# A change to a kernel

A Trainium2 kernel in raw Bass. Each change is traced through the code before it is run; then its result is given, and at the end why.

## The inputs

From the reference program:

~~~python
D_MODEL = 2048
BATCH = 1
SEQ = 512
DEPTH = 1
PLE_DIM = 256
D_CONV = D_MODEL // 2
CONV_K = 3
D_REC = D_MODEL // 2
HG_HEAD_DIM = 128
HG_HEADS = D_REC // HG_HEAD_DIM
HG_VDIM = D_REC // HG_HEADS
CHUNK = 64
EPS = 1e-6
LB_FLOOR = 1e-30
IN_SPLITS = [D_CONV, D_CONV, D_CONV, D_CONV,
             D_REC, D_REC, D_REC, D_REC,
             D_MODEL, D_MODEL]
IN_COLS = sum(IN_SPLITS)
ATTN_WIDTH = D_MODEL // 2
HEAD_DIM_ATTN = 128
N_HEADS_ATTN = ATTN_WIDTH // HEAD_DIM_ATTN
DILATION_PATTERNS = ((128, 1), (512, 4), (2048, 16))
RET_WIDTH = D_MODEL // 2
N_HEADS_RET = 4
RET_V_DIM = RET_WIDTH // N_HEADS_RET
RET_QK_DIM = RET_V_DIM // 2
RET_CHUNK = 128
MIX_WIDTH = ATTN_WIDTH + RET_WIDTH
IN_SPLIT_SIZES = (ATTN_WIDTH, ATTN_WIDTH, ATTN_WIDTH, ATTN_WIDTH,
                  N_HEADS_RET * RET_QK_DIM, N_HEADS_RET * RET_QK_DIM, RET_WIDTH, RET_WIDTH)
IN_PROJ_WIDTH = sum(IN_SPLIT_SIZES)
NORM_EPS = 1e-6
MASK_VALUE = -1e30
_drawn_inputs = setup_inputs
def setup_inputs(seed=0):
    out = dict(first_inputs(seed))
    for name, value in second_inputs(seed + 1).items():
        if name != "x":
            out[name + "_2"] = value
    return out
def setup_inputs(seed=0):
    import zlib
    import numpy as np
    out = dict(_drawn_inputs(seed))
    spreads = {}
    factors = {'norm_mix_g': 3.964,
     'hg_norm_g': 8.0,
     'ple_norm_g': 8.0,
     'final_norm_g': 2.703,
     'norm_gain_2': 8.0,
     'b_ada_2': 3.572,
     'final_gain_2': 2.844}
    for name, (base, spread) in spreads.items():
        noise = np.random.default_rng([zlib.crc32(name.encode()), seed]).standard_normal(out[name].shape)
        drawn = base * np.exp(spread * noise) if base else spread * noise
        out[name] = __import__('jax').numpy.asarray(drawn.astype(out[name].dtype))
    for name, factor in factors.items():
        out[name] = (out[name] * factor).astype(out[name].dtype)
    return out
~~~

## The kernel

This version passes the check below. Parts that the changes do not touch are left out, as marked.

~~~python
from collections import deque
import numpy as np
import concourse.bass as bass
from concourse import mybir
F32 = mybir.dt.float32
F32R = mybir.dt.float32r
F16 = mybir.dt.float16
U16 = mybir.dt.uint16
ALU = mybir.AluOpType
ACT = mybir.ActivationFunctionType
S = 512
D = 2048
EPS = 1e-6
# ... lines 14 to 28 left out
NVEC = _at
class Signal:
    def __init__(self, nc, name, by=1):
        self.sem, self.by, self.n, self.at = nc.alloc_semaphore(name), by, 0, {}
    def step(self, *events):
        self.n += self.by
        for e in events:
            assert e not in self.at, e
            self.at[e] = self.n
        return self.by
# ... lines 39 to 41 left out
    def wait_ge(self, signal, value):
        if self.met.get(signal, 0) < value:
            self.e.wait_ge(signal.sem, value)
            self.met[signal] = value
# ... lines 46 to 115 left out
    for half in range(2):
        for name, c in (("fl", fl), ("q", q), ("iv", iv), ("cg", cg), ("xa", xa), ("bg", bg), ("za", za)):
            add((name, half), "w_in", 0, 16, c + 512 * half)
    for half in range(2):
# ... lines 120 to 150 left out
HALF = [slice(0, 256), slice(256, 512)]
# ... lines 152 to 162 left out
def build(nc, xT, pT, vec, logits, cst, masks, ident, w_in, w_a, w_b, w_o, w_gate, w_proj,
# ... lines 164 to 166 left out
    T, A, V, G, Y = (Engine(e) for e in (nc.tensor, nc.scalar, nc.vector, nc.gpsimd, nc.sync))
    base = 16512
    def sb(name, shape, dt, at):
        return nc.alloc_sbuf_tensor_at(name, [128] + shape, dt, offset=base + at)
# ... lines 171 to 177 left out
    ONES = ONES_R[:, :].bitcast(F32)
    ONE0 = sb("ONE0", [128], F32, 73728 + 10 * 2048)
    IDN = sb("IDN", [128], F32, C0 + 512)
    MASK = sb("MASK", [8, 128], U16, C0 + 1024)
    VV = sb("V", [NVEC], F32, C0 + 3072)
    MOD = sb("MOD", [48], F32, C0 + 3072 + 4 * NVEC)
    SM = sb("SM", [96], F32, C0 + 3264 + 4 * NVEC)
    LOGI = sb("LOGI", [8], F32, C0 + 3648 + 4 * NVEC)
    W0 = C0 + 3680 + 4 * NVEC
# ... lines 187 to 193 left out
    bank = [nc.alloc_psum_tensor(f"bank{i}", [128, 512], F32) for i in range(8)]
    dense = Signal(nc, "dense_matmuls")
    side = Signal(nc, "side_matmuls")
# ... lines 197 to 201 left out
    ev_d = Signal(nc, "bank_read_by_dve")
# ... lines 203 to 209 left out
    stored = Signal(nc, "out_stored", 16)
# ... lines 211 to 215 left out
    turned = [Signal(nc, f"probabilities_turned{u}", 16) for u in range(2)]
    age = list(range(8))
    held = {b: None for b in range(8)}
    banks = {}
    shared = [False]
    def take(n, low, high):
# ... lines 222 to 228 left out
        banks[key] = b
# ... lines 230 to 234 left out
    def pe_dense(name, xh, xl, ready, swap=False, kmap=None, fed=False, cols=slice(0, 512)):
        nk = NK[name]
        mine = take(4, 0, NDENSE)
        banks[name] = mine
# ... lines 239 to 241 left out
        for k in range(nk):
# ... lines 243 to 250 left out
            for q, i, parts in work:
                kk = kmap[q] if kmap else q
# ... lines 253 to 260 left out
                for j in parts:
# ... lines 262 to 271 left out
                    first, final = q == 0 and j == 0, q == nk - 1 and j == 2
                    ins = nc.tensor.matmul(bank[b][:, cols], l, r[:, cols], start=first, stop=final)
# ... lines 274 to 290 left out
                    nc.scalar.copy(WH[:, 0, 0], RAW[:, 0, 0]).then_inc(hi.sem, hi.step("first"))
# ... lines 292 to 358 left out
    def ones_sum(out, src, event=None, start=True, stop=True):
        ins = nc.tensor.matmul(out[:, :], ONES, src, start=start, stop=stop)
# ... lines 361 to 369 left out
        nc.scalar.activation(y, m, ACT.Ln).then_inc(act.sem, act.step((key, "ln")))
        A.wait_ge(act, (yield act, (key, "ln")))
        nc.scalar.activation(y, y, ACT.Exp, scale=-0.5).then_inc(act.sem, act.step((key, "y")))
# ... lines 373 to 375 left out
    def mean_dve(key, scale, m, eps=EPS):
# ... lines 377 to 399 left out
    LF = sb("LF", [4, 512], F32, W0)
    KK = sb("KK", [4, 512], F32, W0 + 8192)
    Q = sb("Q", [4, 512], F32, W0 + 16384)
    VN = sb("VN", [4, 512], F32, W0 + 24576)
# ... lines 404 to 406 left out
    RR = sb("RR", [512], F32, W0 + 73984)
    EE = sb("EE", [2, 512], F32, W0 + 76032)
    XX = sb("XX", [3, 512], F32, W0 + 80128)
    ZO = sb("ZO", [16, 32], F32, W0 + 91392)
    NO = sb("NO", [4, 4], F32, W0 + 93440)
    AT = sb("AT", [512], F32, W0 + 86272)
    KT = sb("KT", [3, 128], F32, W0 + 88320)
    ST = sb("ST", [3, 128], F32, W0 + 89856)
# ... lines 415 to 417 left out
    ATD = AT[:, :].rearrange("p (c x) -> p c x", x=128)
    CH = [slice(128 * c, 128 * c + 128) for c in range(4)]
# ... lines 420 to 432 left out
                                    ).then_inc(ld["msk"].sem, ld["msk"].step(0))
# ... lines 434 to 529 left out
    def forget_act(half):
# ... lines 531 to 559 left out
        for i in range(4):
            A.wait_ge(act, (yield act, ("f_exp", half, i)))
            nc.scalar.activation(FT[i], FT[i], ACT.Ln, bias=1.0).then_inc(act.sem, act.step(("f_ln", half, i)))
# ... lines 563 to 579 left out
        for i in range(4):
            A.wait_ge(act, (yield act, ("f_uexp", half, i)))
            nc.scalar.activation(FU[i], FU[i], ACT.Ln, bias=1.0
# ... lines 583 to 585 left out
    def forget_dve(half):
# ... lines 587 to 593 left out
        for i in range(4):
            V.wait_ge(dense, (yield dense, (("fl", half), i)))
            src = bank[banks["fl", half][i]][:, :]
            if half:
                nc.vector.tensor_copy(LF[:, i], src).then_inc(ev_d.sem, ev_d.step((("fl", half), i)))
            else:
                nc.vector.tensor_tensor(LF[:, i], src, R0[:, :], ALU.mult
                                        ).then_inc(ev_d.sem, ev_d.step((("fl", half), i)))
# ... lines 602 to 605 left out
        for i in range(4):
            V.wait_ge(act, (yield act, ("f_sig", half, i)))
            nc.vector.tensor_scalar(KK[:, i], KK[:, i], OML[:, c0 + i:c0 + i + 1], None, ALU.mult
                                    ).then_inc(dve.sem, dve.step(("kk", half, i)))
# ... lines 610 to 619 left out
        yield from idle(6)
        for i in range(4):
            V.wait_ge(act, (yield act, ("f_uln", half, i)))
            nc.vector.scalar_tensor_tensor(
# ... lines 624 to 631 stand in the diff
        h = 1 << (lev - 1)
        return t.rearrange("p (n x) -> p n x", x=2 * h)[:, :, h:]
    def hgrn_pe(i, hh):
        half = hh // 4
        kk, q = KK[:, i], Q[:, i]
        def product_bank(levels):
            b, was = special_bank(("prod", hh, levels[0]), dve, ("take", hh, levels[-1]))
            for lev in levels:
                banks["prod", hh, lev] = banks["prod", hh, levels[0]]
            if was:
                T.wait_ge(was[0], (yield was))
            return b
        def tile_product(b, y, at, rows, cols):
# ... lines 645 to 656 stand in the diff
            for n in range(16):
                y = 32 * n % 128
                t = level_rows(lev)[:, 32 * n:32 * n + 32]
                c = slice(at + 16 * n, at + 16 * n + 16)
                ins = nc.tensor.matmul(b[y:y + 32, c].rearrange("p (n x) -> p n x", x=h), t,
                                       late(t, lev), start=True, stop=True, tile_position=(0, y))
            return ins
        def across_tiles(b):
            T.wait_ge(dve, (yield dve, ("xl", hh, 6)))
            x = level_rows(6)
            for n in range(8):
                c, p = n // 2, n % 2
                tile_product(b, 64 * p + 32 * (c % 2), 32 * (c // 2),
                             x[:, 64 * n:64 * n + 32], x[:, 64 * n + 32:64 * n + 64])
        def across_halves(b):
            T.wait_ge(dve, (yield dve, ("xl", hh, 7)))
            x = level_rows(7)
            for n in range(8):
                c, p = n // 2, n % 2
                ins = tile_product(b, 64 * (c % 2) + 32 * p, 64 + 64 * (c // 2),
                                   x[:, 64 * n - 32 * p:64 * n - 32 * p + 32], x[:, 128 * c + 64:128 * c + 128])
            return ins
        def chunk_sums(b):
            for j in range(4):
                T.wait_ge(ev_a, (yield ev_a, (("iv", half), j)))
            T.wait_ge(keys_turned, (yield keys_turned, hh))
            T.wait_ge(keys_turned2, (yield keys_turned2, hh))
            for c in range(3):
                ins = nc.tensor.matmul(b[:, CH[c]], KT[:, c], VN[:, c, 128 * i:128 * i + 128], start=True, stop=True)
# ... lines 686 to 693 stand in the diff
        ins.then_inc(side.sem, side.step(("prod", hh, 3)))
        yield
        yield from idle(3)
        b = yield from product_bank((4, 5))
        yield from within_tiles(4, b, 0)
        yield from within_tiles(5, b, 256)
        b = yield from product_bank((6, 7))
        yield from across_tiles(b)
        ins = yield from across_halves(b)
        ins.then_inc(side.sem, side.step(("prod", hh, 7)))
# ... lines 704 to 712 left out
        T.wait_ge(dve, (yield dve, ("take", hh, 7)))
        T.wait_ge(dve, (yield dve, ("queries", hh)))
        T.wait_ge(dve, (yield dve, ("state", hh, 2)))
        for c in range(4):
            ins = nc.tensor.matmul(b[:, CH[c]], AT[:, CH[c]], VN[:, c, 128 * i:128 * i + 128],
                                   start=True, stop=c == 0)
            if c:
                ins = nc.tensor.matmul(b[:, CH[c]], QUERIES[:, CH[c]], ST[:, c - 1], start=False, stop=True)
            if c == 3:
                ins.then_inc(side.sem, side.step(("av", hh)))
        yield
        yield from idle(3)
# ... lines 725 to 730 stand in the diff
            def vw(t):
                return t.rearrange("p (n x) -> p n x", x=2 * h)
            A.use(LNEXP)
            if lev == 1:
# ... lines 735 to 737 left out
            if lev > 2:
                A.wait_ge(dve, (yield dve, ("xl", hh, lev - 2)))
            elif hh % 4 == 0:
                A.wait_ge(dve, (yield dve, ("lf", half, 3)))
            elif lev == 1:
                A.wait_ge(dve, (yield dve, ("keys", hh - 1)))
            else:
                A.wait_ge(dve, (yield dve, (("hn", hh - 1), "m")))
# ... lines 746 to 754 stand in the diff
        A.wait_ge(dve, (yield dve, ("b", hh, 7)))
        A.wait_ge(dve, (yield dve, ("xl", hh, 6)))
        nc.scalar.activation(EE[:, 0, AFTER_START], lf[:, AFTER_START], ACT.Exp
                             ).then_inc(act.sem, act.step(("up", hh, 8)))
        A.wait_ge(dve, (yield dve, ("xl", hh, 7)))
        nc.scalar.activation(EE[:, 1, BEFORE_END], r[:, BEFORE_END], ACT.Exp
                             ).then_inc(act.sem, act.step(("low", hh, 8)))
        yield from idle(6)
        A.wait_ge(side, (yield side, ("av", hh)))
        nc.scalar.activation(EE[:, 0], bank[banks["av", hh]][:, :], ACT.Square
# ... lines 765 to 770 left out
    def hgrn_dve(i, hh):
        half = hh // 4
        lf, kk, q, r = LF[:, i], KK[:, i], Q[:, i], RR[:, :]
        def take_diagonal():
            b = bank[banks["prod", hh, 0]]
            V.wait_ge(ld["msk"], (yield ld["msk"], 0))
            if hh:
                V.wait_ge(side, (yield side, ("av", hh - 1)))
            else:
                V.wait_ge(pool, (yield pool, "at0"))
            V.wait_ge(side, (yield side, ("prod", hh, 3)))
# ... lines 782 to 790 stand in the diff
            src = bank[banks["prod", hh, lev]][:, at:at + 256].rearrange("p (c n x) -> p c n x", c=4, x=h)
            msk = late(MASK[:, lev], lev).unsqueeze(1).broadcast_to([128, 4, 64 // h, h])
            V.wait_ge(side, (yield side, ("prod", hh, 3 if lev < 4 else 7)))
            V.wait_ge(dve, (yield dve, ("take", hh, lev - 1)))
            nc.vector.copy_predicated(ATD.rearrange("p c (n x) -> p c n x", x=2 * h)[:, :, :, h:], msk, src
                                      ).then_inc(dve.sem, dve.step(("take", hh, lev)))
        def take_across(lev):
            b = bank[banks["prod", hh, lev]]
            V.wait_ge(side, (yield side, ("prod", hh, 7)))
            V.wait_ge(dve, (yield dve, ("take", hh, lev - 1)))
            w = 32 * (lev - 5)
            for odd in range(2):
                for p in range(2):
                    if lev == 6:
                        y, rows, cols, at = 64 * p + 32 * odd, slice(64 * p, 64 * p + 32), 64 * p + 32, 0
                    else:
                        y, rows, cols, at = 64 * odd + 32 * p, slice(32 * p, 32 * p + 32), 64, 64
                    src = b[y:y + 32, at:at + 2 * w].rearrange("p (c t) -> p c t", c=2)
                    dst = ATD[rows, odd::2, cols:cols + w]
                    ins = nc.vector.tensor_copy(dst, src)
# ... lines 811 to 817 stand in the diff
            V.wait_ge(act, (yield act, ("up", hh, lev)))
            V.wait_ge(ev_d, (yield ev_d, (("q", half), i)))
            if lev > 4:
# ... lines 821 to 832 stand in the diff
                                    vw(lf)[:, :, 2 * h - 1:2 * h].broadcast_to([128, n, h]), ALU.add
                                    ).then_inc(dve.sem, dve.step(("rr", hh, lev)))
            V.wait_ge(dve, (yield dve, ("rr", hh, lev)))
            nc.vector.tensor_tensor(vw(lf)[:, :, h:], vw(lf)[:, :, h:],
                                    vw(lf)[:, :, h - 1:h].broadcast_to([128, n, h]), ALU.add
# ... lines 838 to 844 stand in the diff
            yield
        V.wait_ge(act, (yield act, ("low", hh, 8)))
        if hh:
# ... lines 848 to 850 left out
        nc.vector.tensor_tensor(KEYS[:, BEFORE_END], kk[:, BEFORE_END], EE[:, 1, BEFORE_END], ALU.mult
# ... lines 852 to 858 left out
        yield from take_within(4)
        yield from take_within(5)
        yield
        V.wait_ge(act, (yield act, ("up", hh, 8)))
        V.wait_ge(side, (yield side, ("prod", hh, 7)))
        nc.vector.tensor_tensor(QUERIES[:, AFTER_START], q[:, AFTER_START], EE[:, 0, AFTER_START], ALU.mult
# ... lines 865 to 873 left out
        for c in (1, 2):
            end = 128 * c + 127
            V.wait_ge(dve, (yield dve, ("state", hh, c - 1)))
            nc.vector.scalar_tensor_tensor(
                out=ST[:, c], in0=ST[:, c - 1], scalar=EE[:, 0, end:end + 1], in1=b[:, CH[c]],
# ... lines 879 to 882 left out
        nc.vector.tensor_reduce(NO[:, 0], EE[:, 0].rearrange("p (c d) -> p c d", c=4), mybir.AxisListType.X, ALU.add
                                ).then_inc(dve.sem, dve.step((("hn", hh), "sum")))
        V.wait_ge(dve, (yield dve, (("hn", hh), "sum")))
# ... lines 886 to 973 left out
    def split_act(tag, dst, src, made_by, gone=None):
# ... lines 975 to 1058 left out
    BQ = sb("BQ", [512], F32, W0 + 98688)
# ... lines 1060 to 1170 left out
    KR = [sb("KR0", [4, 512], F32R, W0 + 16384), sb("KR1", [4, 512], F32R, W0)]
    VAR = [sb("VR0", [4, 512], F32R, W0 + 24576), sb("VR1", [4, 512], F32R, W0 + 8192)]
    TR = sb("TR", [4, 512], F32R, W0 + 81408)
# ... lines 1174 to 1225 left out
    def three(b, high, low, right_high, right_low, start=True, stop=True):
        nc.tensor.matmul(b, high, right_high, start=start, stop=False)
        nc.tensor.matmul(b, high, right_low, start=False, stop=False)
        return nc.tensor.matmul(b, low, right_high, start=False, stop=stop)
# ... lines 1230 to 1233 left out
    def retention_pe(r, left):
# ... lines 1235 to 1245 left out
        for u in range(2):
# ... lines 1247 to 1250 left out
            for c in range(4):
                T.wait_ge(act, (yield act, ("rph", r, c)))
                T.wait_ge(dve, (yield dve, ("rpl", r, c)))
                ins = three(b[:, :], TR[:, 2 + u, 128 * c:128 * c + 128],
# ... lines 1255 to 1310 left out
    def retention_dve(r, left):
# ... lines 1312 to 1326 left out
        def low(c):
# ... lines 1328 to 1362 left out
        half, j = h // 4, h % 4
# ... lines 1364 to 1379 left out
    def values_pe(h):
        half, j = h // 4, h % 4
# ... lines 1382 to 1387 left out
        for c in range(4):
            ins = three(b[:, :], KR[half][:, j, 128 * c:128 * c + 128],
# ... lines 1390 to 1451 left out
    def attention_dve(h, left):
# ... lines 1453 to 1474 left out
        def turn(i):
            u = i // 2
            V.wait_ge(act, (yield act, ("an", h, i)))
            if h:
                V.wait_ge(turned[u], (yield turned[u], (h - 1, u)))
# ... lines 1480 to 1513 left out
        v = slice(128 * (h % 4), 128 * (h % 4) + 128)
# ... lines 1515 to 1534 left out
    def attention_sp(h):
        for u in range(2):
# ... lines 1537 to 1540 left out
            for sj in range(4):
                for ti in range(4):
                    nc.sync.dma_start(PTQ[32 * sj:32 * sj + 32, ti:16:4, 64 * u:64 * u + 64],
                                      ZT[h // 4][u][32 * ti:32 * ti + 32, sj:16:4].rearrange("p c t x -> p c (t x)")
                                      ).then_inc(turned[u].sem, turned[u].step(*([(h, u)] if sj == ti == 3 else [])))
            yield
        yield from idle(2)
    TZ = sb("TZ", [4, 512], F32, W0 + 81408)
    X3 = sb("X3", [16, 512], F32, W0)
    A2 = sb("A2", [512], F32, W0 + 73728)
    G2 = sb("G2", [4, 512], F32, W0 + 75776)
# ... lines 1552 to 1557 stand in the diff
    ZBASE = (8, 12, 0, 4)
    def y_made(k):
        return (dve, ("y", k)) if k >= 8 else (act, ("ay", k))
    def z_rest_dve(zb):
        for i in range(4):
            V.wait_ge(act, (yield act, ("zsig", zb + i)))
            V.wait_ge(ev_d, (yield ev_d, (("z", zb), i)))
# ... lines 1565 to 1567 left out
    def feed_y_act():
        for k in KORDER:
            A.wait_ge(dve, (yield dve, ("gated", k)))
            A.wait_ge(dense, (yield dense, ("unit", FIRST["z", 4] + k // 2)))
            nc.scalar.copy(XH[:, k], YY[:, k]).then_inc(xhi.sem, xhi.step(("y", k)))
# ... lines 1573 to 1580 left out
    def pe():
# ... lines 1582 to 1589 left out
        for half in range(2):
# ... lines 1591 to 1634 left out
        for half in range(2):
# ... lines 1636 to 1640 left out
        for half in range(2):
# ... lines 1642 to 1661 left out
        yield from pe_dense(("out", 3), XH, XL, "y", kmap=KORDER, fed=True, cols=HALF[0])
        turns.specials.append(idle(2))
        turns.specials.append(out_norm_pe(0))
        yield from pe_dense(("out", 4), XH, XL, "y", kmap=KORDER, fed=True, cols=HALF[1])
        yield from last_norm_pe()
    def second_norm_pe():
        yield from idle(5)
        keys = ("r_12", "r_1", "bias")
        taken = [special_bank(key, dve, "bias" if key == "bias" else (key, "m")) for key in keys]
# ... lines 1671 to 1673 left out
        for n, key in enumerate(keys[:2]):
# ... lines 1675 to 1678 left out
            ones_sum(b, AC[:, 1 - n], (key, "sum"))
# ... lines 1680 to 1684 left out
        for i in range(4):
            t = slice(128 * i, 128 * i + 128)
            ins = nc.tensor.matmul(b[:, t], BQ[:, t], ONES, start=True, stop=True)
        ins.then_inc(side.sem, side.step("bias"))
        yield
    def out_norm_pe(h):
        b, was = special_bank(("r_out", h), dve, ("r_out", h, "m"))
        T.wait_ge(was[0], (yield was))
        T.wait_ge(pool, (yield pool, ("acc3", 11)))
        nc.tensor.matmul(b[:, HALF[h]], ONES, A2[:, HALF[h]], start=True, stop=False)
        for i in range(4):
            T.wait_ge(act, (yield act, ("sq3", 12 + i, h)))
# ... lines 1697 to 1713 stand in the diff
                    ins.then_inc(side.sem, side.step(("r_out", 1, "sum", u)))
        for g in range(4):
            for k in range(4 * g, 4 * g + 4):
                T.wait_ge(dve if g == 3 else act, (yield (dve, ("x4h", k)) if g == 3 else (act, ("x4", k))))
# ... lines 1718 to 1723 stand in the diff
                ins.then_inc(side.sem, side.step(("turned", g, u)))
    def act_program():
        turns = act_turns
        A.use(LNEXP)
# ... lines 1728 to 1731 left out
        for half in range(2):
# ... lines 1733 to 1740 left out
            for i in range(4):
# ... lines 1742 to 1747 left out
                nc.scalar.activation(Q[:, i], bank[banks["q", half][i]][:, :], ACT.Sigmoid
                                     ).then_inc(act.sem, act.step(("qsig", half, i)))
            yield from act_dense(("iv", half))
            for i in range(4):
                A.wait_ge(dense, (yield dense, (("iv", half), i)))
                nc.scalar.copy(VN[:, i], bank[banks["iv", half][i]][:, :]
# ... lines 1754 to 1757 left out
            for i in range(4):
                A.wait_ge(dense, (yield dense, (("cg", half), i)))
                A.wait_ge(dve, (yield dve, ("lf", half, 3)))
                nc.scalar.copy(CGB[:, i, 2:], bank[banks["cg", half][i]][:, :]
# ... lines 1762 to 1837 left out
        for g in range(4):
# ... lines 1839 to 1856 left out
            for i in range(4):
                A.wait_ge(dve, (yield dve, ("x2", 12 + i)))
                for u in range(2):
                    if i > 1:
                        A.wait_ge(dve, (yield dve, ("acc2", 10 + i, u)))
                    nc.scalar.activation(SQ2[:, 2 + 2 * u + i % 2], X1[:, 12 + i], ACT.Square,
                                         scale=vcol("fin_g", 12 + i) if u else 1.0
# ... lines 1864 to 1881 left out
        nc.scalar.activation(L8, L8, ACT.Exp, scale=-1.0).then_inc(act.sem, act.step("lg1"))
        A.wait_ge(act, (yield act, "lg1"))
        nc.scalar.activation(L8, L8, ACT.Ln, bias=1.0).then_inc(act.sem, act.step("lg2"))
        for half in range(2):
# ... lines 1886 to 1895 left out
        for half in range(2):
# ... lines 1897 to 1904 left out
            for name, dst in (("ka", K), ("va", Vt)):
                yield from act_dense((name, half))
                A.wait_ge(side, (yield side, ("rv", 3 if half else 1, 1)))
                for i in range(4):
                    if half and name == "va" and i == 2:
                        A.wait_ge(turned[1], (yield turned[1], (3, 1)))
# ... lines 1911 to 1937 left out
        for g in range(3):
# ... lines 1939 to 1942 left out
            for i in range(4):
                j = 4 * g + i
                A.wait_ge(ev_d, (yield ev_d, (("out", g), i)))
                if j > 4:
                    A.wait_ge(pool, (yield pool, ("acc3", j - 4)))
                nc.scalar.activation(G2[:, i] if j else A2[:, :], X3[:, j], ACT.Square
                                     ).then_inc(act.sem, act.step(("sq3", j)))
                A.wait_ge(act, (yield act, ("sq3", j)))
                nc.scalar.activation(X3[:, j], X3[:, j], ACT.Copy, scale=vcol("fg2", j)
                                     ).then_inc(act.sem, act.step(("x4", j)))
        for h in range(2):
# ... lines 1954 to 1959 stand in the diff
                nc.scalar.activation(G2[:, i, HALF[h]], X3[:, 12 + i, HALF[h]], ACT.Square
                                     ).then_inc(act.sem, act.step(("sq3", 12 + i, h)))
            if h == 0:
# ... lines 1963 to 1965 left out
    def squares_act(g):
        for j in range(4 * g, 4 * g + 4):
            A.wait_ge(dve, (yield dve, ("x2", j)))
            for u in range(2):
                scale = vcol("fin_g", j) if u else 1.0
                if j == 0:
                    A.wait_ge(side, (yield side, ("r_ple", "sum")))
# ... lines 1973 to 1977 left out
                    dst = SQ2[:, u]
                nc.scalar.activation(dst, X1[:, j], ACT.Square, scale=scale
                                     ).then_inc(act.sem, act.step(("sq2u", u, j)))
# ... lines 1981 to 1995 stand in the diff
        A.wait_ge(dve, (yield dve, ("r_out", h, "m")))
        nc.scalar.activation(N2[:, 1, HALF[h]], N2[:, 0, HALF[h]], ACT.Ln
                             ).then_inc(act.sem, act.step(("r_out", h, "ln")))
        A.wait_ge(act, (yield act, ("r_out", h, "ln")))
        nc.scalar.activation(N2[:, 1, HALF[h]], N2[:, 1, HALF[h]], ACT.Exp, scale=-0.5
                             ).then_inc(act.sem, act.step(("r_out", h, "y")))
    def last_norm_dve():
        for k in range(12, 16):
            V.wait_ge(act, (yield act, ("sq3", k, 1)))
            V.wait_ge(ev_d, (yield ev_d, (("out", 4), k - 12)))
            nc.vector.tensor_scalar(X3[:, k, HALF[1]], X3[:, k, HALF[1]], vcol("fg2", k), None, ALU.mult
                                    ).then_inc(dve.sem, dve.step(("x4h", k)))
        for u in range(2):
            V.wait_ge(side, (yield side, ("r_out", 1, "sum", u)))
            nc.vector.tensor_scalar(RT[:, 0, u:u + 1], bank[banks["r_out", 1, u]][:, 0:1], 1.0 / D, EPS, ALU.mult,
                                    ALU.add).then_inc(dve.sem, dve.step(("r_out", 1, "m", u)))
        m, y, t = RT[:, 0], RT[:, 1], RT[:, 2]
        V.wait_ge(act, (yield act, ("r_out", 1, "y")))
        nc.vector.tensor_tensor(t, y, y, ALU.mult).then_inc(dve.sem, dve.step(("r_out", 1, "t0")))
        V.wait_ge(dve, (yield dve, ("r_out", 1, "t0")))
        nc.vector.scalar_tensor_tensor(out=t, in0=t, scalar=-0.5, in1=m, op0=ALU.mult, op1=ALU.mult
                                       ).then_inc(dve.sem, dve.step(("r_out", 1, "t")))
        V.wait_ge(dve, (yield dve, ("r_out", 1, "t")))
        nc.vector.scalar_tensor_tensor(out=y, in0=t, scalar=1.5, in1=y, op0=ALU.add, op1=ALU.mult
                                       ).then_inc(dve.sem, dve.step(("r_out", 1, "r")))
# ... lines 2021 to 2028 stand in the diff
            yield from idle(4)
        V.wait_ge(side, (yield side, ("r_out", h, "sum")))
        nc.vector.tensor_scalar(m, bank[banks["r_out", h]][:, HALF[h]], 1.0 / D, EPS, ALU.mult, ALU.add
                                ).then_inc(dve.sem, dve.step(("r_out", h, "m")))
        yield
        V.wait_ge(act, (yield act, ("r_out", h, "y")))
        nc.vector.tensor_tensor(t, y, y, ALU.mult).then_inc(dve.sem, dve.step(("r_out", h, "t0")))
        V.wait_ge(dve, (yield dve, ("r_out", h, "t0")))
        nc.vector.scalar_tensor_tensor(out=t, in0=t, scalar=-0.5, in1=m, op0=ALU.mult, op1=ALU.mult
                                       ).then_inc(dve.sem, dve.step(("r_out", h, "t")))
        V.wait_ge(dve, (yield dve, ("r_out", h, "t")))
        nc.vector.scalar_tensor_tensor(out=y, in0=t, scalar=1.5, in1=y, op0=ALU.add, op1=ALU.mult
                                       ).then_inc(dve.sem, dve.step(("r_out", h, "r")))
        V.wait_ge(dve, (yield dve, ("r_out", h, "r")))
        yield
        for k in range(0, 12, 2):
            for i in range(2):
                V.wait_ge(act, (yield act, ("x4", k + i)))
            nc.vector.tensor_tensor(X3[:, k:k + 2, HALF[h]], X3[:, k:k + 2, HALF[h]],
                                    y.unsqueeze(1).broadcast_to([128, 2, 256]), ALU.mult
                                    ).then_inc(dve.sem, dve.step(("out", k, h)))
            yield
        for k in range(12, 16):
            V.wait_ge(act, (yield act, ("sq3", k, h)))
            nc.vector.scalar_tensor_tensor(
                out=X3[:, k, HALF[h]], in0=X3[:, k, HALF[h]], scalar=vcol("fg2", k), in1=y, op0=ALU.mult,
# ... lines 2055 to 2057 left out
    def out_sp(h):
        if h == 0:
            yield from idle(7)
        for k in range(0, 16, 2):
            last = k + (k >= 12)
            Y.wait_ge(dve, (yield dve, ("out", last, h)))
            nc.sync.dma_start(ov[:, k:k + 2], X3[:, k:k + 2, HALF[h]]
# ... lines 2065 to 2075 stand in the diff
            yield from xg_feed["act"].upto(n)
            yield
        yield from idle(2)
        yield from rsqrt_act("r_12", NN[:, 0], R12)
# ... lines 2080 to 2084 left out
    def second_norm_dve():
# ... lines 2086 to 2098 left out
        nc.vector.scalar_tensor_tensor(out=AC[:, 1], in0=AC[:, 0], scalar=EPS, in1=AC[:, 1], op0=ALU.mult, op1=ALU.add
# ... lines 2100 to 2104 left out
        yield from mean_dve("r_12", 1.0 / D, NN[:, 0], eps=EPS * EPS)
        yield from mean_dve("r_1", 1.0 / D, AC[:, 0])
# ... lines 2107 to 2113 left out
        V.wait_ge(side, (yield side, "bias"))
        nc.vector.tensor_copy(BV, bank[banks["bias"]][:, :].rearrange("p (i t) -> p i t", i=4)[:, :, 0]
                              ).then_inc(dve.sem, dve.step("bias"))
        yield
    def dve_program():
# ... lines 2119 to 2126 left out
        for half in range(2):
# ... lines 2128 to 2135 left out
            for i in range(4):
                V.wait_ge(act, (yield act, ("qsig", half, i)))
                nc.vector.tensor_tensor(Q[:, i], bank[banks["q", half][i]][:, :], Q[:, i], ALU.mult
                                        ).then_inc(ev_d.sem, ev_d.step((("q", half), i)))
# ... lines 2140 to 2245 left out
        for i in range(4):
            V.wait_ge(dense, (yield dense, (("qr", 0), i)))
            nc.vector.tensor_tensor(YY[:, 8 + 2 * i], bank[banks["qr", 0][i]][:, :], R12, ALU.mult
                                    ).then_inc(ev_d.sem, ev_d.step((("qr", 0), i)))
# ... lines 2250 to 2256 left out
        for half in range(2):
# ... lines 2258 to 2262 left out
        for half in range(2):
# ... lines 2264 to 2271 left out
        for zb in ZBASE:
# ... lines 2273 to 2281 left out
            for i in range(4):
# ... lines 2283 to 2285 left out
                nc.vector.tensor_tensor(YY[:, k], YY[:, k], bank[banks["z", zb][i]][:, :], ALU.mult
                                        ).then_inc(ev_d.sem, ev_d.step((("z", zb), i)))
# ... lines 2288 to 2290 left out
        for g in range(5):
            yield from dve_dense(("out", g), y_feed["dve"])
            c = HALF[g - 3] if g > 2 else slice(0, 512)
            for i in range(4):
# ... lines 2295 to 2303 stand in the diff
                    nc.vector.tensor_tensor(A2[:, c], A2[:, c], G2[:, 0, c], ALU.add
                                            ).then_inc(dve.sem, dve.step("acc3_12"))
            if g == 3:
                turns.specials.append(out_norm_dve(0))
        yield from turns.finish(turns.specials)
        yield from to_end(last_norm_dve())
    def pool_program():
# ... lines 2311 to 2313 left out
        for hh in range(8):
            if hh:
                G.wait_ge(act, (yield act, ("low", hh - 1, 8)))
# ... lines 2317 to 2338 left out
        G.wait_ge(xlo, (yield xlo, ("h2", 15)))
        nc.gpsimd.dma_start(CT[:, :, :], cst[:, 0:2 * TOEP].rearrange("p (a b) -> p a b", a=2)
                            ).then_inc(ld["cst"].sem, ld["cst"].step("first"))
        nc.gpsimd.dma_start(CM[:, :, :], cst[:, 2 * TOEP:].rearrange("p (a b) -> p a b", a=3)
# ... lines 2343 to 2349 stand in the diff
    def sp():
        turns = sp_turns
        def load_x(ks):
            s = ld[f"x{ks[0]}"]
# ... lines 2354 to 2367 left out
        for half in range(2):
# ... lines 2369 to 2447 left out
    for lev in range(1, 8):
# ... lines 2449 to 2451 left out
def kernel(**inputs):
# ... lines 2453 to 2477 left out
    first, last = r.results[0]["out"]
    return np.concatenate([first.T, last.reshape(S // 2, D)], 0)[None]
~~~

## The check

Each version is built for the chip and then run in the instruction-level simulator with its race detector on. The run must end, and the outputs must be finite and agree with the reference within bounds. A version can fail by a data race, a semaphore race, a deadlock, NaN or inf, wrong values, a read of memory that it has not written, or a refusal by the build. The simulator fills memory that was never written with NaN and refuses most reads of bytes that still belong to an earlier tile.

## Change 1, to the kernel above

~~~diff
--- before.py
+++ after.py
@@ -624,8 +624,9 @@
                 out=LF[:, i], in0=FT[i], scalar=A8[:, c0 + i:c0 + i + 1], in1=FU[i], op0=ALU.max,
                 op1=ALU.add).then_inc(dve.sem, dve.step(("lf", half, i)))
     XX4 = sb("XX4", [512], F32, W0 + 98560)
+    XQ = sb("XQ", [16, 48], F32, W0 + 98560)
     def level_rows(lev):
-        return XX4[:, :] if lev % 4 == 3 else XX[:, lev % 4]
+        return XX4[:, :] if lev == 7 else XX[:, {2: 2, 3: 1, 4: 0, 5: 1, 6: 2}[lev]]
     QUERIES = XX[:, 1]
     BEFORE_END, AFTER_START = slice(0, 384), slice(128, 512)
     def late(t, lev):
@@ -645,12 +646,12 @@
             w = rows.shape[-1]
             n = cols.shape[-1]
             return nc.tensor.matmul(b[y:y + w, at:at + n], rows, cols, start=True, stop=True, tile_position=(0, y))
-        def diagonal(b):
+        def pairs_and_diagonal(b):
             T.wait_ge(dve, (yield dve, ("kk", half, i)))
-            T.wait_ge(ev_d, (yield ev_d, (("q", half), i)))
+            T.wait_ge(act, (yield act, ("xq", hh)))
+            T.wait_ge(dve, (yield dve, ("xu", hh, 1)))
             for n in range(16):
-                t = slice(32 * n, 32 * n + 32)
-                tile_product(b, 32 * (n % 4), 256 + 32 * (n // 4), kk[:, t], q[:, t])
+                tile_product(b, 32 * (n % 4), 48 * (n // 4), kk[:, 32 * n:32 * n + 32], XQ[:, n])
         def within_tiles(lev, b, at):
             h = 1 << (lev - 1)
             T.wait_ge(dve, (yield dve, ("xl", hh, lev)))
@@ -686,8 +687,7 @@
             ins.then_inc(side.sem, side.step(("sums", hh)))
         yield from idle(3)
         b = yield from product_bank((0, 1))
-        yield from diagonal(b)
-        yield from within_tiles(1, b, 0)
+        yield from pairs_and_diagonal(b)
         b = yield from product_bank((2, 3))
         yield from within_tiles(2, b, 0)
         ins = yield from within_tiles(3, b, 256)
@@ -725,6 +725,11 @@
     def hgrn_act(i, hh):
         half = hh // 4
         lf, r = LF[:, i], RR[:, :]
+        A.wait_ge(ev_d, (yield ev_d, (("q", half), i)))
+        if hh:
+            A.wait_ge(side, (yield side, ("prod", hh - 1, 7)))
+        nc.scalar.copy(XQ[:, :, 0:32], Q[:, i].rearrange("p (n x) -> p n x", x=32)
+                       ).then_inc(act.sem, act.step(("xq", hh)))
         for lev in range(1, 8):
             h = 1 << (lev - 1)
             E = EE[:, lev % 2]
@@ -746,9 +751,9 @@
             nc.scalar.activation(vw(E)[:, :, h:], vw(lf)[:, :, h:], ACT.Exp
                                  ).then_inc(act.sem, act.step(("up", hh, lev)))
             if lev == 1:
-                A.wait_ge(pool, (yield pool, ("r", hh)))
-            else:
-                A.wait_ge(dve, (yield dve, ("rr", hh, lev - 1)))
+                yield
+                continue
+            A.wait_ge(dve, (yield dve, ("rr", hh, lev - 1)))
             nc.scalar.activation(vw(E)[:, :, :h], vw(r)[:, :, :h], ACT.Exp
                                  ).then_inc(act.sem, act.step(("low", hh, lev)))
             yield
@@ -782,9 +787,19 @@
             for y in range(0, 128, 32):
                 rows = slice(y, y + 32)
                 msk = MASK[rows, 0, rows].unsqueeze(1).broadcast_to([32, 4, 32])
-                src = b[rows, 256:384].rearrange("p (c t) -> p c t", c=4)
+                src = b[rows, 0:192].rearrange("p (c t) -> p c t", c=4)[:, :, 0:32]
                 ins = nc.vector.copy_predicated(ATD[rows, :, rows], msk, src)
             ins.then_inc(dve.sem, dve.step(("take", hh, 0)))
+        def take_pairs():
+            b = bank[banks["prod", hh, 0]]
+            V.wait_ge(side, (yield side, ("prod", hh, 3)))
+            V.wait_ge(dve, (yield dve, ("take", hh, 0)))
+            for y in range(0, 128, 32):
+                rows = slice(y, y + 32)
+                msk = MASK[rows, 1, y + 1:y + 32:2].unsqueeze(1).broadcast_to([32, 4, 16])
+                src = b[rows, 0:192].rearrange("p (c t) -> p c t", c=4)[:, :, 32:48]
+                ins = nc.vector.copy_predicated(ATD[rows, :, y + 1:y + 32:2], msk, src)
+            ins.then_inc(dve.sem, dve.step(("take", hh, 1)))
         def take_within(lev):
             h = 1 << (lev - 1)
             at = 256 if lev in (3, 5) else 0
@@ -811,7 +826,7 @@
             ins.then_inc(dve.sem, dve.step(("take", hh, lev)))
         for lev in range(1, 8):
             h, u = 1 << (lev - 1), lev % 2
-            E, X = EE[:, u], level_rows(lev)
+            E = EE[:, u]
             n = S // (2 * h)
             def vw(t):
                 return t.rearrange("p (n x) -> p n x", x=2 * h)
@@ -821,12 +836,21 @@
                 V.wait_ge(side, (yield side, ("prod", hh, 3)))
             elif hh % 4:
                 V.wait_ge(dve, (yield dve, ("o", hh - 1)))
-            nc.vector.tensor_tensor(vw(X)[:, :, h:], vw(q)[:, :, h:], vw(E)[:, :, h:], ALU.mult
-                                    ).then_inc(dve.sem, dve.step(("xu", hh, lev)))
-            V.wait_ge(act, (yield act, ("low", hh, lev)))
-            V.wait_ge(dve, (yield dve, ("kk", half, i)))
-            nc.vector.tensor_tensor(vw(X)[:, :, :h], vw(kk)[:, :, :h], vw(E)[:, :, :h], ALU.mult
-                                    ).then_inc(dve.sem, dve.step(("xl", hh, lev)))
+            if lev == 1:
+                if hh:
+                    V.wait_ge(side, (yield side, ("prod", hh - 1, 7)))
+                V.wait_ge(pool, (yield pool, ("r", hh)))
+                nc.vector.tensor_tensor(XQ[:, :, 32:48], q[:, 1:512:2].rearrange("p (n x) -> p n x", x=16),
+                                        E[:, 1:512:2].rearrange("p (n x) -> p n x", x=16), ALU.mult
+                                        ).then_inc(dve.sem, dve.step(("xu", hh, 1), ("xl", hh, 1)))
+            else:
+                X = level_rows(lev)
+                nc.vector.tensor_tensor(vw(X)[:, :, h:], vw(q)[:, :, h:], vw(E)[:, :, h:], ALU.mult
+                                        ).then_inc(dve.sem, dve.step(("xu", hh, lev)))
+                V.wait_ge(act, (yield act, ("low", hh, lev)))
+                V.wait_ge(dve, (yield dve, ("kk", half, i)))
+                nc.vector.tensor_tensor(vw(X)[:, :, :h], vw(kk)[:, :, :h], vw(E)[:, :, :h], ALU.mult
+                                        ).then_inc(dve.sem, dve.step(("xl", hh, lev)))
             if lev > 1:
                 V.wait_ge(dve, (yield dve, ("b", hh, lev - 1)))
             nc.vector.tensor_tensor(vw(r)[:, :, :h], vw(r)[:, :, :h],
@@ -838,7 +862,7 @@
                                     ).then_inc(dve.sem, dve.step(("b", hh, lev)))
             if lev == 5:
                 yield from take_diagonal()
-                yield from take_within(1)
+                yield from take_pairs()
             if lev == 6:
                 yield from take_within(2)
                 yield from take_within(3)
@@ -1552,6 +1576,7 @@
     N2 = sb("N2", [3, 512], F32, W0 + 83968)
     OT = sb("OT", [2, 2048], F32, 0)
     RT = N2[:, :, 256:258]
+    EPS1 = N2[:, 0, 258:259]
     ov = out[0].rearrange("(k p) s -> p k s", p=128)
     ot = out[1].rearrange("(u t r) s -> t u (r s)", u=2, t=128)
     ZNEXT = {8: 12, 12: 0, 0: 4}
@@ -1697,17 +1722,19 @@
             ins = nc.tensor.matmul(b[:, HALF[h]], ONES, G2[:, i, HALF[h]], start=False, stop=i == 3)
             if i == 3:
                 ins.then_inc(side.sem, side.step(("r_out", h, "sum")))
+    QUARTER = [slice(256, 384), slice(384, 512)]
+    PARTS = [HALF, [slice(0, 512)], [slice(0, 512)], [slice(0, 512)]]
     def last_norm_pe():
         for u in range(2):
             b, was = special_bank(("r_out", 1, u), dve, ("r_out", 1, "m", u))
             T.wait_ge(was[0], (yield was))
         for i in range(4):
-            if i == 0:
-                T.wait_ge(dve, (yield dve, "acc3_12"))
-            else:
-                T.wait_ge(act, (yield act, ("sq3", 12 + i, 1)))
             src = G2[:, i] if i else A2
             for u in range(2):
+                if i == 0:
+                    T.wait_ge(dve, (yield dve, "acc3_12"))
+                else:
+                    T.wait_ge(act, (yield act, "sq3_quarter" if (i, u) == (3, 0) else ("sq3", 12 + i, 1)))
                 ins = nc.tensor.matmul(bank[banks["r_out", 1, u]][:, 0:1], src[:, 256 + 128 * u:384 + 128 * u],
                                        ONES[:, 0:1], start=i == 0, stop=i == 3)
                 if i == 3:
@@ -1718,6 +1745,8 @@
             for u in range(2):
                 b, was = special_bank(("turned", g, u), dve if u else act, ("o1", g, u))
                 T.wait_ge(was[0], (yield was))
+                if g == 3:
+                    T.wait_ge(act, (yield act, ("r_out", 1, "ln", u)))
                 for n in range(4):
                     ins = nc.tensor.transpose(b[:, 128 * n:128 * n + 128],
                                               X3[:, 4 * g + n, 256 + 128 * u:384 + 128 * u], IDN[:, :])
@@ -1954,6 +1983,12 @@
             yield from act_dense(("out", 3 + h), y_feed["act"])
             A.use(LNEXP)
             for i in range(4):
+                if (h, i) == (1, 3):
+                    for u in range(2):
+                        A.wait_ge(ev_d, (yield ev_d, (("out", 4), 3) if u else ("quarter", 15)))
+                        nc.scalar.activation(G2[:, 3, QUARTER[u]], X3[:, 15, QUARTER[u]], ACT.Square
+                                             ).then_inc(act.sem, act.step(("sq3", 15, 1) if u else "sq3_quarter"))
+                    continue
                 A.wait_ge(ev_d, (yield ev_d, (("out", 3 + h), i)))
                 if h == 0:
                     A.wait_ge(pool, (yield pool, ("acc3", 8 + i)))
@@ -1981,15 +2016,20 @@
             yield
             yield
     def last_norm_act():
-        A.wait_ge(dve, (yield dve, ("r_out", 1, "m", 1)))
-        nc.scalar.activation(RT[:, 1], RT[:, 0], ACT.Ln).then_inc(act.sem, act.step(("r_out", 1, "ln")))
-        A.wait_ge(act, (yield act, ("r_out", 1, "ln")))
+        A.wait_ge(pool, (yield pool, "eps"))
+        for u in range(2):
+            A.wait_ge(side, (yield side, ("r_out", 1, "sum", u)))
+            nc.scalar.activation(RT[:, 1, u:u + 1], bank[banks["r_out", 1, u]][:, 0:1], ACT.Ln, bias=EPS1, scale=1.0 / D
+                                 ).then_inc(act.sem, act.step(("r_out", 1, "ln", u)))
+        A.wait_ge(act, (yield act, ("r_out", 1, "ln", 1)))
         nc.scalar.activation(RT[:, 1], RT[:, 1], ACT.Exp, scale=-0.5).then_inc(act.sem, act.step(("r_out", 1, "y")))
         A.wait_ge(dve, (yield dve, ("r_out", 1, "r")))
         for g in range(4):
             A.wait_ge(side, (yield side, ("turned", g, 0)))
-            nc.scalar.activation(OT[:, 0, 512 * g:512 * g + 512], bank[banks["turned", g, 0]][:, :], ACT.Copy,
-                                 scale=RT[:, 1, 0:1]).then_inc(act.sem, act.step(("o1", g, 0)))
+            for c in PARTS[g]:
+                nc.scalar.activation(OT[:, 0, 512 * g + c.start:512 * g + c.stop], bank[banks["turned", g, 0]][:, c],
+                                     ACT.Copy, scale=RT[:, 1, 0:1]
+                                     ).then_inc(act.sem, act.step(("o1", g, 0) if c.stop == 512 else ("o1", "first", 0)))
     def out_norm_act(h):
         if h == 0:
             yield from idle(4)
@@ -2021,8 +2061,10 @@
         V.wait_ge(dve, (yield dve, ("r_out", 1, "r")))
         for g in range(4):
             V.wait_ge(side, (yield side, ("turned", g, 1)))
-            nc.vector.tensor_scalar(OT[:, 1, 512 * g:512 * g + 512], bank[banks["turned", g, 1]][:, :], RT[:, 1, 1:2],
-                                    None, ALU.mult).then_inc(dve.sem, dve.step(("o1", g, 1)))
+            for c in PARTS[g]:
+                nc.vector.tensor_scalar(OT[:, 1, 512 * g + c.start:512 * g + c.stop], bank[banks["turned", g, 1]][:, c],
+                                        RT[:, 1, 1:2], None, ALU.mult
+                                        ).then_inc(dve.sem, dve.step(("o1", g, 1) if c.stop == 512 else ("o1", "first", 1)))
     def out_norm_dve(h):
         m, y, t = (N2[:, i, HALF[h]] for i in range(3))
         if h == 0:
@@ -2065,11 +2107,10 @@
                               ).then_inc(stored.sem, stored.step((k, h)))
             yield
     def last_sp():
-        for g, last in ((0, 0), (1, 1), (2, 3)):
+        for c, last in ((slice(0, 256), "first"), (slice(256, 1024), 1), (slice(1024, 2048), 3)):
             for u in range(2):
                 Y.wait_ge(dve if u else act, (yield dve if u else act, ("o1", last, u)))
-                c = slice(512 * g, 512 * last + 512)
-                nc.sync.dma_start(ot[:, u, c], OT[:, u, c]).then_inc(stored.sem, stored.step(("o1", g, u)))
+                nc.sync.dma_start(ot[:, u, c], OT[:, u, c]).then_inc(stored.sem, stored.step(("o1", last, u)))
     def second_norm_act():
         yield from idle(2)
         for n in (14, 16):
@@ -2295,9 +2336,11 @@
                 j = 4 * min(g, 3) + i
                 V.wait_ge(dense, (yield dense, (("out", g), i)))
                 V.wait_ge(ld[f"x3_{min(g, 3)}"], (yield ld[f"x3_{min(g, 3)}"], 0))
-                nc.vector.scalar_tensor_tensor(
-                    out=X3[:, j, c], in0=bank[banks["out", g][i]][:, c], scalar=MOD[:, 32 + j:33 + j],
-                    in1=X3[:, j, c], op0=ALU.mult, op1=ALU.add).then_inc(ev_d.sem, ev_d.step((("out", g), i)))
+                for p in (QUARTER if (g, i) == (4, 3) else [c]):
+                    nc.vector.scalar_tensor_tensor(
+                        out=X3[:, j, p], in0=bank[banks["out", g][i]][:, p], scalar=MOD[:, 32 + j:33 + j],
+                        in1=X3[:, j, p], op0=ALU.mult, op1=ALU.add
+                        ).then_inc(ev_d.sem, ev_d.step((("out", g), i) if p.stop == c.stop else ("quarter", j)))
                 if g == 4 and i == 1:
                     V.wait_ge(pool, (yield pool, ("acc3", 11)))
                     V.wait_ge(act, (yield act, ("sq3", 12, 1)))
@@ -2343,7 +2386,9 @@
                             ).then_inc(ld["cst"].sem, ld["cst"].step(0))
         for j in range(1, 12):
             G.wait_ge(act, (yield act, ("sq3", j)))
-            if j > 1:
+            if j == 1:
+                nc.gpsimd.memset(EPS1, EPS).then_inc(pool.sem, pool.step("eps"))
+            else:
                 G.wait_ge(pool, (yield pool, ("acc3", j - 1)))
             nc.gpsimd.tensor_tensor(A2[:, :], A2[:, :], G2[:, j % 4], ALU.add
                                     ).then_inc(pool.sem, pool.step(("acc3", j)))
~~~

### Trace

1. Hunks in order.
 - `XQ` [16,48] F32 at W0+98560, the start of `XX4`; `level_rows` remapped (level 3 to XX[:,1], level 7 to XX4).
 - PE: `pairs_and_diagonal` replaces `diagonal` and `within_tiles(1)`; bank columns 0..191.
 - ACT: copy of Q into XQ[:,:,0:32], event ("xq",hh); low(hh,1) removed.
 - DVE: `take_diagonal` re-addressed, `take_pairs` new, the level 1 product goes to XQ[:,:,32:48].
 - `EPS1` = N2[:,0,258:259], a pool memset; ACT takes Ln straight from PSUM.
 - QUARTER splits for row 15; PARTS splits the g=0 output; `last_sp` slices change; PE gets a g==3 wait.

2. XQ bytes. 16*48*4 = 3072, so W0+98560..101632; XX4 ends at 100608. Growth is 1024 bytes. Other tenants above 100608 and C0 are in lines left out, so neither an earlier owner nor the total can be formed. BQ (98688..100736) belongs to the later block.

3. Does XX4 (level 7) collide with XQ? DVE writes XX4 only with lev > 4, under `V.wait_ge(side, (yield side, ("prod", hh, 3)))`. That increment sits on a matmul after the 16 pair matmuls, and matmuls complete in program order on TensorE by the Trainium skill (TensorE page). PE itself waited ("xq",hh) and ("xu",hh,1). The other way, ACT and DVE both wait ("prod",hh-1,7) before XQ is rewritten, and PE read XX4 before that count. Ordered both ways.

4. XX rows. Level 3 now writes XX[:,1], as level 1 did. QUERIES of hh-1 there is read by av(hh-1); `elif hh % 4` waits ("o", hh-1). For hh=4 the wait is skipped, as it was for level 1; does anything protect it? ACT's Square of hh=3 waits ("av",3), and the ("hn",3) sum on DVE comes after that in DVE's own stream, before head 4. Level 5 rewrites XX[:,1] only after prod(hh,3), which covers level 3's matmuls. Rows 2 and 0 keep their users.

5. Removed low(hh,1). It computed exp of the even columns of r as the pool initialises it. The new product uses raw kk, which is right if r starts at zero. The initialiser at lines 2317 onward is left out; the scan at each level adds the block end into r's first halves, which needs a zero start. The wait on pool ("r",hh) went with it, and DVE now has `V.wait_ge(pool, (yield pool, ("r", hh)))` before rr(hh,1). ACT's level 2 low waits rr(hh,1), so every reader of r is ordered. The kk wait moved off level 1, but level 1 no longer reads kk on DVE; PE still waits ("kk",half,i).

6. EE[:,1]: level 1 writes the odd columns only, and DVE reads `E[:, 1:512:2]`, exactly those. Level 3 waits ("xl",hh,1), which `dve.step(("xu", hh, 1), ("xl", hh, 1))` still registers. The even columns are not read at level 1.

7. Pair geometry. n=0: y=0, columns 0..47; n=5: y=32, columns 48..95; n=15: y=96, columns 144..191. Output [32,48] from lhsT kk [128,32] and rhs XQ[:,n] [128,48]. `take_diagonal` reads `[:, :, 0:32]` per chunk, `take_pairs` reads 32:48. Column x there is odd time 2x+1 of the tile; the target is ATD[rows, :, y+1:y+32:2], 16 wide. The mask MASK[rows,1,y+1:y+32:2] has the same columns that `late` chose for level 1. Each matmul has start=True, stop=True, so no accumulation is broken. The values match.

8. Events: product_bank((0,1)) releases on ("take",hh,1), now stepped by `take_pairs` after a wait on take 0. Level 2's take waits take 1. Could ACT and PE block each other? xq(hh) needs prod(hh-1,7), which depends on ACT work of hh-1 issued before; no cycle.

9. EPS1. Column 258 of row 0 misses RT's 256 and 257 and HALF[0]. Its bytes at W0+85000 lie inside TZ. The memset follows act ("sq3",1), which follows ev_d (("out",0),1), which follows a dense group that consumed all the gated rows. TZ's readers precede that. ACT waits pool "eps" before the bias read.

10. Ln: `bank[...][:, 0:1]` in PSUM, scale 1/D, bias a [128,1] pointer: legal for ScalarE. Each u waits its own ("sum",u). Exp waits ln 1, a higher count than ln 0. DVE's use of m follows t0, a later count on the same semaphore, so m is complete.

11. Does the bank now have two unordered readers? ACT's Ln and DVE's `tensor_scalar` for ("m",u) both start from side ("sum",u) and read column 0 of the same bank. The Trainium skill (PSUM page) says ScalarE and VectorE reads of one bank and quadrant at the same time collide on the chip. That is a real exposure. Yet neither access writes, so an ordering detector over memory contents has no conflicting pair; whether this check tests read against read is not shown. The suspicion stays open.

12. Reuse of these banks: release is recorded only for DVE's m, so PE could overwrite under ACT's Ln. `if g == 3: T.wait_ge(act, ... "ln", u)` covers the seventh and eighth turned banks. With oldest-first choice over eight banks, g 0..2 take the six others and g 3 takes these two. The body of `take` is left out; the placement of the wait fits that rotation.

13. Quarters. DVE writes X3[:,15,256:384] ("quarter",15), then 384:512 (("out",4),3). ACT squares each after its own event; PE's i=3,u=0 waits "sq3_quarter", u=1 waits ("sq3",15,1). DVE's scaling waits ("sq3",15,1), after both reads. G2[:,3] was freed by the pool acc3 11 wait at h=0.

14. Output. PARTS[0] steps "first" on stop 256 and ("o1",0,u) on stop 512. `last_sp` sends 0..256 after "first", 256..1024 after ("o1",1), 1024..2048 after ("o1",3); counts on one engine cover the earlier pieces. Event names stay unique, and the slices tile 2048.

15. Weighing: no certain fault shows. The riskiest new access is the double read of the sum bank (B if read pairs count), followed by the unseen bytes above W0+100608. XQ sharing XX4 closes with the ("prod",hh-1,7) and ("prod",hh,3) waits. The forecast is a pass.

Verdict before the run: it passes the check (chance of passing: 67 in 100).

### Result

The version failed with a data race.

~~~text
PsumBankConflict: PSUM bank conflict (core 0): Activation READ(bank2) and the earlier DVE READ(bank2) both use PSUM bank 2, partitions 0-31, and nothing orders them: the earlier instruction is DVE instruction #2249 and engine Activation is only synchronized with DVE instructions through #2244.
Prior Instruction I-22946 : DVE TensorScalarPtr wait:S[side_matmuls]>=107 out=[dt.float32@N2_138_set+256:[[1536, 128], [1, 1]]] in=[dt.float32@bank2_set:[[512, 128], [1, 1]], 0.00048828125, 0.000001] op0=AluOpType.mult reverse0=False op1=AluOpType.add reverse1=False apply_transpose=False is_tensor_scalar_addr=False is_scalar_tensor_tensor=False is_tensor_tensor_scan=False negate_second_output=False  update:S[dve_work]++1
Current Instruction I-22940 : ACT Activation wait:S[side_matmuls]>=107 out=[dt.float32@N2_138_set+768:[[1536, 128], [1, 1]]] in=[dt.float32@bank2_set:[[512, 128], [1, 1]], dt.float32@N2_138_set+258:[[1536, 128], [1, 1]], 0.00048828125, 0] func=ActivationFunctionType.Ln  update:S[act_work]++1
~~~

## Trying a fix

Step 11 found it. Bank2 is the u=0 sum bank: DVE #2249 is the "m" `tensor_scalar`, and the Activation is the new Ln. Both wait side_matmuls 107; ACT knows DVE only through #2244. DVE needs "m" later, so it should wait for each Ln.

~~~diff
--- before.py
+++ after.py
@@ -2048,4 +2048,5 @@
         for u in range(2):
             V.wait_ge(side, (yield side, ("r_out", 1, "sum", u)))
+            V.wait_ge(act, (yield act, ("r_out", 1, "ln", u)))
             nc.vector.tensor_scalar(RT[:, 0, u:u + 1], bank[banks["r_out", 1, u]][:, 0:1], 1.0 / D, EPS, ALU.mult,
                                     ALU.add).then_inc(dve.sem, dve.step(("r_out", 1, "m", u)))
~~~

Each DVE read of a sum bank now follows the Ln that read it, for u=0 and u=1, and the bank's release through "m" now covers both readers. No Ln waits on "m", only on pool "eps" and the side count, so no cycle appears. ACT still reads PSUM directly. What remains is the tail after the stop: the turned banks, the split output pieces and the final values, none yet shown to run. A pass is likely. Chance of passing: 88 in 100.

The patched version passed the check.

The passing run confirms that the added wait clears the conflict; it was not run on a chip. The wait cures the fault by fixing the order of the two reads of each sum bank; `Ln` still reads PSUM and waits for no "m". The kept `side` wait is redundant there, and so is the `g == 3` wait, as "m" now follows `Ln` and releases both banks. No run tested the other hunks alone.

## Why change 1 failed

The rule that decides is that two engines on one PSUM bank and quadrant need an order, reads against reads included: the check enforces it, and the Trainium skill's PSUM page has it. Before the change ACT waited for `("r_out", 1, "m", 1)` and read `RT[:, 0]` in SBUF.

On a chip (not run) that page measured such reads colliding, with an error and wrong data; two short reads released together may overlap, so harm is possible.

The trace in hindsight. Step 11 found the exact pair and the skill rule, and left the suspicion open because "an ordering detector over memory contents has no conflicting pair". That reasoning holds only for a detector that looks for a write; this check also wants reads by two engines of one PSUM bank and quadrant ordered. A shared wait on the producer was all that the printed lines showed between the two readers.

Step 15 is false where it says "no certain fault shows": the missing order can be read from the printed lines. Its chance of passing leaned on an unproved reading of the check.

Step 12 looked only at PE's reuse of the bank. The `g == 3` wait that it quotes orders PE after ACT but orders nothing between ACT and DVE. Its fit to the bank rotation is unproved, since the body of `take` is not printed.

The second doubt, bytes above W0+100608, called for no edit: the patched version passes with `XQ` where the change put it.

To carry over. When a change makes a second engine access a PSUM bank and quadrant, check that waits, direct or through other engines, order the two accesses; a shared wait on the producer does not, even where neither access writes.
